# A change to a kernel

A Trainium2 kernel in Tile. Each change is traced through the code before it is run; then its result is given, and at the end why.

## The inputs

From the reference program:

~~~python
D_MODEL = 1024
BATCH = 1
SEQ = 256
DEPTH = 2
REL_BUCKETS = 32
REL_MAX_EXACT = 16
REL_MAX_DIST = 128
ATTN_HEADS = 8
GLA_HEADS = 4
GLA_DK = 64
GLA_DV = 128
GLA_RANK = 16
GLA_TAU = 16.0
GLA_CHUNK = 64
SWA_HEADS = ATTN_HEADS
SWA_KV_HEADS = 2
SWA_DH = 64
SWA_WINDOW = 128
MOBA_HEADS = ATTN_HEADS
MOBA_KV_HEADS = 2
MOBA_DH = 128
MOBA_BLOCK = 256
MOBA_TOPK = 3
MOBA_Q_CHUNK = 32
EPS = 1e-6
A_WIDTH = GLA_HEADS * GLA_DV
B_WIDTH = SWA_HEADS * SWA_DH
C_WIDTH = MOBA_HEADS * MOBA_DH
EVEN_WIDTH = A_WIDTH + B_WIDTH
EVEN_SPLITS = (GLA_HEADS * GLA_DK, GLA_HEADS * GLA_DK, A_WIDTH, GLA_RANK, A_WIDTH,
               B_WIDTH, SWA_KV_HEADS * SWA_DH, SWA_KV_HEADS * SWA_DH, B_WIDTH)
EVEN_COLS = 2832
ODD_SPLITS = (C_WIDTH, MOBA_KV_HEADS * MOBA_DH, MOBA_KV_HEADS * MOBA_DH, C_WIDTH)
ODD_COLS = 2560
N_EVEN = (DEPTH + 1) // 2
N_ODD = DEPTH // 2
PLE_DIM = 256
N_EVEN_2 = (DEPTH + 1) // 2
N_ODD_2 = DEPTH // 2
DA_HEADS = 4
DA_HEAD_DIM = 64
ROPE_THETA = 500000.0
def setup_inputs(seed=0):
    out = dict(first_inputs(seed))
    for name, value in second_inputs(seed + 1).items():
        if name != "x":
            out[name + "_2"] = value
    for name, value in third_inputs(seed + 2).items():
        if name != "x":
            out[name + "_3"] = value
    return out
def setup_inputs(seed=0):
    import zlib
    import numpy as np
    out = dict(_drawn_inputs(seed))
    spreads = {}
    factors = {'c_ln_b_2': 2.748,
     'attn_norm_g_3': 2.7,
     'mla_q_norm_g_3': 8.0,
     'mla_kv_norm_g_3': 8.0,
     'ffn_norm_g_3': 4.087,
     'final_norm_g_3': 2.979}
    for name, (base, spread) in spreads.items():
        noise = np.random.default_rng([zlib.crc32(name.encode()), seed]).standard_normal(out[name].shape)
        drawn = base * np.exp(spread * noise) if base else spread * noise
        out[name] = jnp.asarray(drawn.astype(out[name].dtype))
    for name, factor in factors.items():
        out[name] = (out[name] * factor).astype(out[name].dtype)
    return out
~~~

## The kernel

This version passes the check below. Parts that the changes do not touch are left out, as marked.

~~~python
import math
from contextlib import ExitStack, contextmanager
import numpy as np
import concourse.bass as bass
import concourse.tile as tile
from concourse import mybir
F32 = mybir.dt.float32
F32R = mybir.dt.float32r
I32 = mybir.dt.int32
U32 = mybir.dt.uint32
AF = mybir.ActivationFunctionType
ALU = mybir.AluOpType
AX = mybir.AxisListType
PSUM = bass.MemoryType.PSUM
DRAM = bass.MemoryType.DRAM
P = 128
D = 1024
NEG = -1.0e30
FF = 2816
NE = 8
EPS = 1e-6
PK_SPEC = [
    ("norm_gain0", 8), ("norm_gain1", 8), ("ln_mix0", 8), ("ln_mix1", 8), ("ln_ffn0", 8),
    ("ln_ffn1", 8), ("ln_ple0", 8), ("ln_ple1", 8), ("final_gain", 8), ("final_norm_2", 8), ("attn_norm", 8), ("ffn_norm", 8),
    ("gla_gain", 1), ("subln", 1), ("mla_q_norm", 2), ("mla_kv_norm", 1), ("gla_b_up", 2),
    ("conv_w", 12), ("b_s", 8), ("sinks", 8), ("lam", 256), ("rel_bias", 8), ("w_up", 256),
    ("router", 64),
]
PK_OFF = {}
_o = 0
for _n, _w in PK_SPEC:
    PK_OFF[_n] = (_o, _w)
    _o += _w
PK_W = _o
def pack_params(I):
    pk = np.zeros((P, PK_W), np.float32)
    def put(name, a):
        o, w = PK_OFF[name]
        assert a.shape[1] == w, name
        pk[:a.shape[0], o:o + w] = a
    def cols(v):
        return np.asarray(v, np.float32).reshape(-1, P).T
    for i in range(2):
        put(f"norm_gain{i}", cols(I["norm_gain"][i]))
        put(f"ln_mix{i}", cols(I["ln_mix_2"][i]))
        put(f"ln_ple{i}", cols(I["ln_ple_2"][i]))
        put(f"ln_ffn{i}", cols(I["ln_ffn_2"][i]))
    put("final_gain", cols(I["final_gain"]))
    put("final_norm_2", cols(I["final_norm_2"]))
    put("attn_norm", cols(I["attn_norm_g_3"][0]))
    put("ffn_norm", cols(I["ffn_norm_g_3"][0]))
    put("gla_gain", cols(I["gla_norm_gain"][0]))
    put("subln", cols(I["a_subln_2"][0]))
    put("mla_q_norm", cols(I["mla_q_norm_g_3"][0]))
    put("mla_kv_norm", cols(I["mla_kv_norm_g_3"][0]))
    put("gla_b_up", cols(I["gla_b_up"][0]))
    put("conv_w", I["a_conv_w_2"][0].reshape(4, P, 3).transpose(1, 0, 2).reshape(P, 12))
    put("b_s", I["c_b_s_2"][0].T)
    put("sinks", np.broadcast_to(I["swa_sinks"][0][None], (P, 8)))
    put("lam", np.broadcast_to(I["a_lambda_2"][0].reshape(1, 256), (P, 256)))
    put("rel_bias", I["rel_bias"])
    put("w_up", I["gla_w_up"][0])
    put("router", I["router_w_2"][0].reshape(8, P, 8).transpose(1, 0, 2).reshape(P, 64))
    return pk
def host_layout(I):
    return {
        "final_gain": I["final_gain"].reshape(1, D),
        "final_norm_2": I["final_norm_2"].reshape(1, D),
        "final_norm_g_3": I["final_norm_g_3"].reshape(1, D),
        "ln_ffn1": I["ln_ffn_2"][1:2],
        "c_ln_g_2": I["c_ln_g_2"].reshape(1, D),
        "c_ln_b_2": I["c_ln_b_2"].reshape(1, D),
        "c_w_sT": np.ascontiguousarray(I["c_w_s_2"][0].transpose(2, 0, 1)),
        "positions_2": np.ascontiguousarray(I["positions_2"].reshape(2, P).T),
    }
def t5_bucket(n):
    n = np.maximum(n, 0)
    nf = np.maximum(n, 1).astype(np.float32)
    large = 16 + (np.log(nf / np.float32(16)) / np.float32(math.log(8.0)) * np.float32(16)).astype(np.int32)
    large = np.minimum(large, 31)
    return np.where(n < 16, n, large)
CONSTS = {
    "ck": [("ident", 128), ("caus", 256), ("ones", 128), ("invf", 8)],
    "ce": [("gmask", 512), ("bd", 128), ("swap64", 128)],
    "cr": [("bk_onehot", 384), ("bk_mask", 384), ("wmask", 256)],
# ... lines 86 to 89 left out
C_OFF, C_W = {}, {}
# ... lines 91 to 96 left out
def constants():
    f = np.float32
    p = np.arange(P)
    C = {g: np.zeros((P, w), f) for g, w in C_W.items()}
    def put(name, a):
        g, o, w = C_OFF[name]
        C[g][:a.shape[0], o:o + w] = a
# ... lines 104 to 143 left out
    return C
class NextX:
    def __init__(s, k, g, row, tag, width, off):
        s.k, s.row, s.off = k, row, off
        s.pair = k.x_pair(tag, [P, 8, width])
        s.ssq = k.ts(8)
        if row is None:
            s.g = g
        else:
            s.grow = k.bcast(row)
            s.g = k.ts(8)
            k.nc.vector.tensor_tensor(out=s.g, in0=k.p(row), in1=g, op=ALU.mult)
    def half(s, i):
        k, nc, h = s.k, s.k.nc, s.k.h
        for cp in (2 * i, 2 * i + 1):
            ps = k.mm([P, 2, 256])
            for c in range(2):
                for t in range(2):
                    nc.tensor.transpose(ps[:, c, t * P:(t + 1) * P], h[:, t, (2 * cp + c) * P:(2 * cp + c + 1) * P], k.ident)
            for c in range(2):
                j = 2 * cp + c
                k.split_ps(s.pair[0][:, j, s.off:s.off + 256], s.pair[1][:, j, s.off:s.off + 256], ps[:, c], s.g[:, j:j + 1])
        cs = slice(512 * i, 512 * i + 512)
        for t in range(2):
            junk = k.t2([P, 512])
            nc.scalar.activation(junk, h[:, t, cs], AF.Square, accum_out=s.ssq[:, 2 * i + t:2 * i + t + 1])
            if s.row is not None:
                junk = k.t2([P, 512])
                nc.vector.tensor_tensor(out=junk, in0=h[:, t, cs], in1=s.grow[:, cs], op=ALU.mult)
                nc.scalar.activation(junk, junk, AF.Square, accum_out=s.ssq[:, 4 + 2 * i + t:5 + 2 * i + t])
    def end(s):
        k, nc = s.k, s.k.nc
        n = 2 if s.row is None else 4
        sq = s.ssq[:, :2 * n].rearrange("p (a b c) -> p a b c", b=2, c=2)
        m = k.ts(n)
        ms = k.ts(2) if s.row is None else k.cp.tile([P, 2], F32, name=k.nm("cp_"))
        mv = m.rearrange("p (a c) -> p a c", c=2)
        nc.vector.tensor_tensor(out=mv, in0=sq[:, :, 0], in1=sq[:, :, 1], op=ALU.add)
        nc.vector.tensor_scalar(ms, m[:, 0:2], 1.0 / D, EPS, op0=ALU.mult, op1=ALU.add)
        if s.row is None:
            s.r = k.rsqrt(ms, 2)
            return
        m2 = k.ts(2)
        nc.vector.tensor_scalar(m2, ms, EPS, None, op0=ALU.mult)
        for t in range(2):
            nc.vector.scalar_tensor_tensor(m2[:, t:t + 1], m[:, 2 + t:3 + t], 1.0 / D, m2[:, t:t + 1], op0=ALU.mult, op1=ALU.add)
        s.r = k.rsqrt(m2, 2)
        s.ms = ms
    def settle(s):
        k, nc, h = s.k, s.k.nc, s.k.h
        r1, grow = k.rsqrt(s.ms, 2), k.bcast(s.row)
        for t in range(2):
            nc.vector.scalar_tensor_tensor(h[:, t], h[:, t], r1[:, t:t + 1], grow, op0=ALU.mult, op1=ALU.mult)
class Last:
    def __init__(s, k):
        s.k = k
        s.ssq = k.ts(4)
        s.grow = k.bcast("final_norm_g_3")
    def half(s, i):
        k, nc, h = s.k, s.k.nc, s.k.h
        cs = slice(512 * i, 512 * i + 512)
        for t in range(2):
            junk = k.t2([P, 512])
            nc.scalar.activation(junk, h[:, t, cs], AF.Square, accum_out=s.ssq[:, 2 * i + t:2 * i + t + 1])
            nc.gpsimd.tensor_tensor(out=h[:, t, cs], in0=h[:, t, cs], in1=s.grow[:, cs], op=ALU.mult)
    def end(s):
        k, nc, h = s.k, s.k.nc, s.k.h
        ms = k.ts(2)
        nc.vector.tensor_tensor(out=ms, in0=s.ssq[:, 0:2], in1=s.ssq[:, 2:4], op=ALU.add)
        nc.vector.tensor_scalar(ms, ms, 1.0 / D, EPS, op0=ALU.mult, op1=ALU.add)
        r = k.rsqrt(ms, 2)
        out = k.A["out"].rearrange("(t p) d -> p t d", p=P)
        for i in range(2):
            cs = slice(512 * i, 512 * i + 512)
            for t in range(2):
                if t == 0:
                    nc.scalar.activation(h[:, t, cs], h[:, t, cs], AF.Copy, scale=r[:, t:t + 1])
                else:
                    nc.vector.tensor_scalar(h[:, t, cs], h[:, t, cs], r[:, t:t + 1], None, op0=ALU.mult)
                nc.sync.dma_start(out[:, t, cs], h[:, t, cs])
class RouterX:
    def __init__(s, k):
        s.k = k
        s.xT, s.hg = k.t8([P, 8, 256]), k.t8([P, 2, D])
        s.ssq = k.ts(4)
        s.grow = k.bcast("ln_ffn1")
        s.lg = k.mm([P, 2, 8])
        s.N = [a.rearrange("p a b -> p (a b)").rearrange("p (t d) -> p t d", t=2) for a in k.x_pair("X", [P, 8, 256])]
    def half(s, i):
        k, nc, h = s.k, s.k.nc, s.k.h
        g, rw = k.p("ln_ffn1"), k.p("router")
        for cp in (2 * i, 2 * i + 1):
            ps = k.mm([P, 2, 256])
            for c in range(2):
                for t in range(2):
                    nc.tensor.transpose(ps[:, c, t * P:(t + 1) * P], h[:, t, (2 * cp + c) * P:(2 * cp + c + 1) * P], k.ident)
            for c in range(2):
                j = 2 * cp + c
                if c == 0:
                    nc.scalar.activation(s.xT[:, j], ps[:, c], AF.Copy, scale=g[:, j:j + 1])
                else:
                    nc.vector.tensor_scalar(s.xT[:, j], ps[:, c], g[:, j:j + 1], None, op0=ALU.mult)
        for j in range(4 * i, 4 * i + 4):
            for t in range(2):
                nc.tensor.matmul(s.lg[:, t], lhsT=s.xT[:, j, t * P:(t + 1) * P], rhs=rw[:, 8 * j:8 * j + 8],
                                 start=(j == 0 and t == 0), stop=(j == 7), skip_group_check=True)
        cs = slice(512 * i, 512 * i + 512)
        for t in range(2):
            nc.gpsimd.tensor_tensor(out=s.hg[:, t, cs], in0=h[:, t, cs], in1=s.grow[:, cs], op=ALU.mult)
            k.split_sb(s.N[0][:, t, cs], s.N[1][:, t, cs], s.hg[:, t, cs])
            junk = k.t2([P, 512])
            nc.scalar.activation(junk, h[:, t, cs], AF.Square, accum_out=s.ssq[:, 2 * i + t:2 * i + t + 1])
    def end(s):
        k = s.k
        s.L = k.sm16()
        k.nc.vector.tensor_copy(s.L, s.lg)
class Spare:
    def __init__(s, k):
        s.k, s.n = k, 0
    def tile(s, shape, dt, tag, name):
        if s.n % 2 == 0:
            s.t = s.k.xp.tile([P, 2 * D], F32, tag="Y" + "hl"[s.n // 2 % 2], name=name)
        s.n += 1
        return s.t[:, :D] if s.n % 2 else s.t[:, D:]
class K:
    UE = 1056
    def __init__(s, ctx, tc, A):
        s.tc, s.nc, s.A = tc, tc.nc, A
        pool = lambda name, bufs, **kw: ctx.enter_context(tc.tile_pool(name=name, bufs=bufs, **kw))
        nc = s.nc
        s.n = 0
        s.cp = pool("cp", 1)
        s.NR, s.NH = 8, 4
        s.wr, s.wh, s.wl = pool("wr", s.NR), pool("wh", s.NH), pool("wl", s.NH)
        s.xp = pool("xp", 1)
        s.sm = pool("sm", 48)
        s.dp = pool("dp", 1, space=DRAM)
        s.ct = {}
        s.h = s.cp.tile([P, 2, D], F32, name="h")
        x = A["x"].rearrange("(t p) d -> p t d", p=P)
        ck = s.cp.tile([P, C_W["ck"]], F32, name="ck")
        s.ct["ck"] = ck
        nc.sync.dma_start(ck[:, :P], A["ck"][:, :P])
        for t in range(2):
            nc.sync.dma_start(s.h[:, t], x[:, t])
        s.pk = s.cp.tile([P, PK_W], F32, name="pk")
        nc.sync.dma_start(s.pk, A["pk"])
        nc.sync.dma_start(ck[:, P:], A["ck"][:, P:])
        s.ident = s.c("ident")
    @contextmanager
    def phase(s, name, b8=0, b4=0, b2=0, b1=0, raw=0, hl=0, ring=None, ps=(("mm", 4), ("acc", 2), ("fil", 2)), extra=()):
        with ExitStack() as st:
            pool = lambda nm, bufs, **kw: st.enter_context(
                s.tc.tile_pool(name=f"{name}_{nm}", bufs=bufs, reuse_waits="tile", **kw))
            s.b8 = pool("b8", b8) if b8 else None
            s.b4 = pool("b4", b4) if b4 else None
            s.b2 = pool("b2", b2) if b2 else None
            s.b1 = pool("b1", b1) if b1 else None
            s.one = pool("one", 1)
            mk = lambda base, n, nm, m: [base] * n + ([pool(nm, m)] * m if m else [])
            s.raws, s.his, s.los = mk(s.wr, s.NR, "xr", raw), mk(s.wh, s.NH, "xh", hl), mk(s.wl, s.NH, "xl", hl)
            if ring is not None:
                s.raws = s.raws + [ring[0]] * ring[1]
            s.nraw = s.nhl = 0
            s.psp = {t: pool(f"ps_{t}", n, space=PSUM) for t, n in ps}
            yield
    def consts(s, g):
        s.ct[g] = s.one.tile([P, C_W[g]], F32, name=s.nm(g))
        s.nc.sync.dma_start(s.ct[g], s.A[g])
    def c(s, name):
        g, o, w = C_OFF[name]
        return s.ct[g][:, o:o + w]
    def p(s, name):
        o, w = PK_OFF[name]
        return s.pk[:, o:o + w]
    def nm(s, b):
        s.n += 1
        return f"{b}{s.n}"
    def t8(s, shape, dt=F32):
        return s.b8.tile(shape, dt, tag="b8", name=s.nm("b8_"))
    def t4(s, shape, dt=F32):
        return s.b4.tile(shape, dt, tag="b4", name=s.nm("b4_"))
    def t2(s, shape, dt=F32):
        return s.b2.tile(shape, dt, tag="b2", name=s.nm("b2_"))
    def t1(s, shape, dt=F32):
        return s.one.tile(shape, dt, name=s.nm("one_"))
    def t1p(s, shape, dt=F32):
        return s.b1.tile(shape, dt, tag="b1", name=s.nm("b1_"))
    def ts(s, n=8, dt=F32):
        return s.sm.tile([P, n], dt, tag="sm", name=s.nm("sm_"))
    def sm16(s):
        return s.cp.tile([P, 2, 8], F32, name=s.nm("cp_"))
    def ps(s, tag, shape=(P, 512)):
        return s.psp[tag].tile(list(shape), F32, tag=tag, name=s.nm(tag))
    def mm(s, shape=(P, 512)):
        return s.ps("mm", shape)
    def acc(s, shape=(P, 512)):
        return s.ps("acc", shape)
    def x_pair(s, tag, shape):
        return tuple(s.xp.tile(shape, F32R, tag=f"{tag}{q}", name=s.nm(f"{tag}{q}_")) for q in "hl")
    def load(s, srcs, kper, n):
        m = kper * n
        raw = s.raws[s.nraw % len(s.raws)].tile([P, s.UE], F32, tag="raw", name=s.nm("raw"))
        s.nraw += 1
        v, o = raw[:, :m].rearrange("p (k n) -> p k n", k=kper), 0
        for src in srcs if isinstance(srcs, tuple) else (srcs,):
            w = src.shape[1]
            s.nc.sync.dma_start(v[:, :, o:o + w], src.rearrange("(k p) n -> p k n", p=P))
            o += w
        return raw, kper, n
    def split(s, raw, kper, n, pad=0):
        nc = s.nc
        m = kper * n
        i = s.nhl % len(s.his)
        s.nhl += 1
        hi = s.his[i].tile([P, s.UE], F32R, tag="hi", name=s.nm("hi"))
        lo = s.los[i].tile([P, s.UE], F32R, tag="lo", name=s.nm("lo"))
        if pad:
            nc.gpsimd.memset(hi[:, m:m + pad].bitcast(F32), 0.0)
            nc.gpsimd.memset(lo[:, m:m + pad].bitcast(F32), 0.0)
        nc.scalar.copy(hi[:, :m], raw[:, :m])
        nc.vector.tensor_tensor(out=lo[:, :m], in0=raw[:, :m], in1=hi[:, :m].bitcast(F32), op=ALU.subtract)
        if pad:
            return hi[:, :m + pad], lo[:, :m + pad]
        v = lambda t: t[:, :m].rearrange("p (k n) -> p k n", k=kper)
        return v(hi), v(lo)
    def pieces(s, W, k0, kc, c0, n):
        kper = max(1, min(kc, s.UE // n))
        return [(k, W[(k0 + k) * P:(k0 + min(k + kper, kc)) * P, c0:c0 + n], min(kper, kc - k)) for k in range(0, kc, kper)]
    def units(s, W, k0, kc, c0, n, pre=()):
        for i, (k, src, kp) in enumerate(s.pieces(W, k0, kc, c0, n)):
            raw = pre[i] if i < len(pre) else s.load(src, kp, n)
            hi, lo = s.split(*raw)
            for j in range(kp):
                yield k + j, hi[:, j], lo[:, j]
    def mm3(s, out, lh, ll, rh, rl, start, stop, skip=False):
        nc = s.nc
        nc.tensor.matmul(out, lhsT=lh, rhs=rh, start=start, stop=False, skip_group_check=skip)
        nc.tensor.matmul(out, lhsT=ll, rhs=rh, start=False, stop=False, skip_group_check=skip)
        nc.tensor.matmul(out, lhsT=lh, rhs=rl, start=False, stop=stop, skip_group_check=skip)
    def TS(s, W, kc, c0, n, xs, toks, outs, pre=()):
        xh, xl = xs
        for k, hi, lo in s.units(W, 0, kc, c0, n, pre):
            for i, o in enumerate(toks):
                s.mm3(outs[i], xh[:, k, o:o + P], xl[:, k, o:o + P], hi, lo, k == 0, k == kc - 1)
    def WS_mm(s, blocks, k, kc, hi, lo, xs, tok0, ntok, started):
        for o, co, bank in blocks:
            st = bank not in started
            started.add(bank)
            s.mm3(o, hi[:, co:co + P], lo[:, co:co + P], xs[0][:, k, tok0:tok0 + ntok], xs[1][:, k, tok0:tok0 + ntok],
                  st, k == kc - 1, True)
    def WS(s, W, kc, c0, n, xs, nblk, tok0=0, ntok=256, tag="fil"):
        per = 2 if ntok <= 256 else 1
        banks = [s.ps(tag, [P, 2, 256] if per == 2 else [P, ntok]) for _ in range(-(-nblk // per))]
        blocks = [(banks[j // per][:, j % per] if per == 2 else banks[j], j * P, j // per) for j in range(nblk)]
        started = set()
        for k, hi, lo in s.units(W, 0, kc, c0, n):
            s.WS_mm(blocks, k, kc, hi, lo, xs, tok0, ntok, started)
        return banks
    def rsqrt(s, ms, n, rows=P):
# ... lines 404 to 418 left out
        return y
    def next_x(s, g, row=None, tag="X", width=256, off=0):
        return NextX(s, g, row, tag, width, off)
    def split_ps(s, hi, lo, ps, scale):
        nc = s.nc
        if scale is None:
            nc.scalar.copy(hi, ps)
            nc.vector.tensor_tensor(out=lo, in0=ps, in1=hi.bitcast(F32), op=ALU.subtract)
        else:
            nc.scalar.activation(hi, ps, AF.Copy, scale=scale)
            nc.vector.scalar_tensor_tensor(lo, ps, scale, hi.bitcast(F32), op0=ALU.mult, op1=ALU.subtract)
    def split_sb(s, hi, lo, x):
        s.nc.scalar.copy(hi, x)
        s.nc.gpsimd.tensor_tensor(out=lo, in0=x, in1=hi.bitcast(F32), op=ALU.subtract)
    def spread(s, r, out=None):
        nc = s.nc
        dg, rb = s.t1([P, 2, P]), s.t1([P, 256]) if out is None else out
        ps = s.mm([P, 2, P])
        for t in range(2):
            nc.vector.tensor_scalar(dg[:, t], s.ident, r[:, t:t + 1], None, op0=ALU.mult)
        for t in range(2):
            nc.tensor.matmul(ps[:, t], lhsT=s.c("ones"), rhs=dg[:, t], start=(t == 0), stop=True, skip_group_check=True)
        nc.scalar.copy(rb, ps.rearrange("p a b -> p (a b)"))
        return rb
    def bc(s, rb, n=2):
        return rb[:, None, :].to_broadcast([P, n, rb.shape[1]])
    def bcast(s, name):
        t = s.t4([P, D])
        s.nc.sync.dma_start(t, s.A[name].to_broadcast([P, D]))
        return t
    def out_proj(s, W, ys, h, nx, tags=("fil", "acc")):
        for nb in range(2):
            o = [s.ps(tags[nb]) for _ in range(2)]
            s.TS(W, 8, nb * 512, 512, ys, [0, P], o)
            cs = slice(nb * 512, (nb + 1) * 512)
            for t in range(2):
                s.nc.vector.tensor_tensor(out=h[:, t, cs], in0=o[t], in1=h[:, t, cs], op=ALU.add)
            nx.half(nb)
        nx.end()
    def evac(s, i, out, ps):
        if i % 2 == 0:
            s.nc.scalar.copy(out, ps)
        else:
            s.nc.vector.tensor_copy(out, ps)
    def probs(s, q, k, add, heads, init, st, ns=(128, 256)):
        nc = s.nc
        mx, neg, sm = st
        E = [s.t2([P, 2, n]) for n in ns]
        c0 = 2 * heads[0]
# ... lines 468 to 483 left out
    def stats(s, nh):
        return [s.t1([P, 2 * nh]) for _ in range(3)]
    def probs_T(s, E0, E1, h):
        pt = s.mm([P, 3, 128])
        s.nc.tensor.transpose(pt[:, 0], E0, s.ident)
        s.nc.tensor.transpose(pt[:, 1], E1[:, :128], s.ident)
        s.nc.tensor.transpose(pt[:, 2], E1[:, 128:], s.ident)
        PT = s.t2([P, 3, 128])
        s.evac(h, PT, pt)
        return PT
    def ahead(s, n, first, second, depth=2):
        got = [first(i) for i in range(min(depth, n))]
        for i in range(n):
            if i + depth < n:
                got.append(first(i + depth))
            second(i, got[i])
    def attend(s, q, k, v, add, init, st, O, meta=None):
        nc = s.nc
        m = 0 if meta is None else 16
        def first(j):
            E = s.probs(q, k, add, (2 * j, 2 * j + 1), init, st, (128 + m, 256 + m))
            if m:
                for t in range(2):
                    nc.gpsimd.tensor_copy(meta[:, t, 2 * j:2 * j + 2], E[t][:, :, :m])
            return E
        def second(j, E):
            PT = [s.probs_T(E[0][:, i, m:], E[1][:, i, m:], i) for i in range(2)]
            for i in range(2):
                h = 2 * j + i
                nc.tensor.matmul(O[0][:, h], lhsT=PT[i][:, 0], rhs=v(h, 0), start=(h == 0), stop=False, skip_group_check=True)
                nc.tensor.matmul(O[1][:, h], lhsT=PT[i][:, 1], rhs=v(h, 0), start=(h == 0), stop=False, skip_group_check=True)
                nc.tensor.matmul(O[1][:, h], lhsT=PT[i][:, 2], rhs=v(h, 1), start=False, stop=False, skip_group_check=True)
        s.ahead(4, first, second)
    def by_head(s, r, t):
        return r.rearrange("p (j t i) -> p j t i", t=2, i=2)[:, :, t][:, :, :, None].to_broadcast([P, 4, 2, 64])
# ... lines 519 to 539 left out
    def tok_to_T(s, x, nblk, gain, Y, y0):
        for j in range(0, nblk, 2):
            ps = s.mm([P, 2, 256])
            for c in range(2):
                for t in range(2):
                    s.nc.tensor.transpose(ps[:, c, t * P:(t + 1) * P], x[:, t, (j + c) * P:(j + c + 1) * P], s.ident)
            s.split_ps(Y[0][:, y0 + j:y0 + j + 2], Y[1][:, y0 + j:y0 + j + 2], ps, gain)
    def rel_tables(s, Bm, Bs):
        nc = s.nc
        cr = s.t4([P, C_W["cr"]])
        s.ct["cr"] = cr
        nc.sync.dma_start(cr, s.A["cr"])
        ps = s.mm()
        nc.tensor.matmul(ps[:8, :384], lhsT=s.p("rel_bias")[:32, :8], rhs=s.c("bk_onehot")[:32], start=True, stop=True)
        rows = s.t2([8, 384])
        nc.vector.tensor_tensor(out=rows, in0=ps[:8, :384], in1=s.c("bk_mask")[:8], op=ALU.add)
        d0, d1 = s.dp.tile([8, 384], F32, name="relrows"), s.dp.tile([P, 8, 384], F32, name="relskew")
        nc.sync.dma_start(d0, rows)
        a = d0[:]
        nc.sync.dma_start(d1, bass.AP(tensor=a.tensor, offset=a.offset, ap=[[0, P], [384, 8], [1, 384]]))
        a = d1[:]
        nc.sync.dma_start(Bm, bass.AP(tensor=a.tensor, offset=a.offset + 127, ap=[[3071, P], [384, 8], [1, 256]]))
        nc.gpsimd.tensor_tensor(out=Bs, in0=Bm, in1=s.c("wmask")[:, None, :].to_broadcast([P, 8, 256]), op=ALU.add)
    def first_x(s, *a, **kw):
        if getattr(s, "x", None) is None:
            s.x = s.next_x(*a, **kw)
            s.x.half(0)
            s.x.half(1)
            s.x.end()
    def block1(s):
        with s.phase("b1", b8=4, b4=7, b2=12):
            s.first_x(s.p("norm_gain0"))
            s.even()
            s.odd()
    def even(s):
        nc, A = s.nc, s.A
        h = s.h
        W = A["w_in_even"][0]
        X = s.x.pair
        ad = s.mm()
        ag = [s.acc(), s.acc()]
        for k, hi, lo in s.units(W, 0, 8, 1024, 528):
            s.mm3(ad[:, :256], hi[:, :P], lo[:, :P], X[0][:, k], X[1][:, k], k == 0, k == 7)
            for t in range(2):
                s.mm3(ag[t], X[0][:, k, t * P:(t + 1) * P], X[1][:, k, t * P:(t + 1) * P], hi[:, 16:], lo[:, 16:], k == 0, k == 7)
        r = s.x.r
        rb = s.spread(r)
        s.consts("ce")
        adT = s.t2([P, 256])
        nc.vector.tensor_tensor(out=adT, in0=ad[:, :256], in1=rb, op=ALU.mult)
        rh = s.t1([P, 2])
        nc.vector.tensor_scalar(rh, r, 0.5, None, op0=ALU.mult)
        def gate(ps):
            g = s.t4([P, 2, 512])
            for t in range(2):
                nc.scalar.activation(g[:, t], ps[t], AF.Tanh, scale=rh[:, t:t + 1])
                nc.vector.scalar_tensor_tensor(g[:, t], g[:, t], 1.0, ps[t], op0=ALU.add, op1=ALU.mult)
            return g
# ... lines 598 to 663 left out
        S = s.t8([P, 2, 4, 256])
# ... lines 665 to 697 left out
        Y = s.x_pair("Y", [P, 8, 256])
        og = s.head_norm(ops, sg, rh)
        st = s.stats(8)
        O = [s.acc([P, 8, 64]) for _ in range(2)]
        half = lambda h_: slice(h_ % 2 * 64, h_ % 2 * 64 + 64)
# ... lines 703 to 728 left out
    def odd(s):
        nc, A = s.nc, s.A
        h = s.h
        W = A["w_in_odd"][0]
        X, r = s.x.pair, s.x.r
        kps, vp = s.mm([P, 2, 256]), s.acc([P, 2, 256])
        for k, hi, lo in s.units(W, 0, 8, 1024, 512):
            s.WS_mm([(kps[:, 0], 0, 0), (kps[:, 1], P, 0)], k, 8, hi, lo, X, 0, 256, set([0]) if k else set())
            for t in range(2):
                s.mm3(vp[:, t], X[0][:, k, t * P:(t + 1) * P], X[1][:, k, t * P:(t + 1) * P], hi[:, 256:], lo[:, 256:], k == 0 and t == 0, k == 7, True)
        rb = s.spread(r)
        kT, cv = s.t2([P, 2, 256]), s.t2([P, 2, 256])
        nc.vector.tensor_tensor(out=kT, in0=kps, in1=s.bc(rb), op=ALU.mult)
        for t in range(2):
            nc.scalar.activation(cv[:, t], vp[:, t], AF.Copy, scale=r[:, t:t + 1])
        qT = s.t8([P, 8, 256])
        for pn in range(2):
            for i, b in enumerate(s.WS(W, 8, pn * 512, 512, X, 4)):
                j = pn * 4 + 2 * i
                nc.vector.scalar_tensor_tensor(qT[:, j:j + 2], b, 128 ** -0.5, s.bc(rb), op0=ALU.mult, op1=ALU.mult)
        oT = s.t8([P, 8, 256])
        st = s.stats(8)
        rs = s.t1([P, 16])
        def first(j):
            return s.probs(lambda h_, t: qT[:, h_, t * P:(t + 1) * P], lambda h_, n: kT[:, h_ // 4, :n],
                           lambda h_, t: s.Bm[:, h_, 128 * (1 - t):], (2 * j, 2 * j + 1), lambda h_, t: -3.0e38, st)
        def second(j, E):
            nc.vector.reciprocal(rs[:, 4 * j:4 * j + 4], st[2][:, 4 * j:4 * j + 4])
            for t in range(2):
                for i in range(2):
                    c = 4 * j + 2 * t + i
                    if t == 0:
                        nc.scalar.activation(E[t][:, i], E[t][:, i], AF.Copy, scale=rs[:, c:c + 1])
                    else:
                        nc.vector.tensor_scalar(E[t][:, i], E[t][:, i], rs[:, c:c + 1], None, op0=ALU.mult)
            PT = [s.probs_T(E[0][:, i], E[1][:, i], i) for i in range(2)]
            o = s.acc([P, 2, 256])
            for i in range(2):
                vv = lambda c: cv[:, c, j // 2 * 128:j // 2 * 128 + 128]
                nc.tensor.matmul(o[:, i], lhsT=vv(0), rhs=PT[i][:, 0:2], start=(i == 0), stop=False, skip_group_check=True)
                nc.tensor.matmul(o[:, i, 128:], lhsT=vv(1), rhs=PT[i][:, 2], start=False, stop=True, skip_group_check=True)
            nc.scalar.activation(oT[:, 2 * j:2 * j + 2], o, AF.Copy, scale=0.5)
        s.ahead(4, first, second)
        gT = s.t8([P, 8, 256])
        for pn in range(2):
            for i, b in enumerate(s.WS(W, 8, 1536 + pn * 512, 512, X, 4)):
                g = gT[:, pn * 4 + 2 * i:pn * 4 + 2 * i + 2]
                nc.vector.tensor_tensor(out=g, in0=b, in1=s.bc(rb), op=ALU.mult)
                th = s.t2([P, 2, 256])
                nc.scalar.activation(th, g, AF.Tanh, scale=0.5)
                nc.vector.scalar_tensor_tensor(g, th, 1.0, g, op0=ALU.add, op1=ALU.mult)
        Y = s.x_pair("Y", [P, 8, 256])
        for i in range(4):
            cs = slice(2 * i, 2 * i + 2)
            nc.vector.tensor_tensor(out=oT[:, cs], in0=oT[:, cs], in1=gT[:, cs], op=ALU.mult)
            s.split_sb(Y[0][:, cs], Y[1][:, cs], oT[:, cs])
        s.x = s.next_x(s.p("ln_mix0"), "final_gain")
        s.out_proj(A["w_out_odd"][0], Y, h, s.x)
    def ffn(s, x, w1, w3, w2, h, nx, filler=None):
        nc = s.nc
        o = [[s.acc(), s.acc()] for _ in range(2)]
        pend = rb = None
        nblocks = FF // P
        groups = [(0, 2)] + [(g, 4) for g in range(2, nblocks, 4)]
        def second(g0, nblk, hp):
            end = g0 + nblk == nblocks
            us = s.units(w2, g0, nblk, 0, D)
            for group in ([list(us)] if end else [[u] for u in us]):
                for nb in range(2):
                    cs = slice(nb * 512, (nb + 1) * 512)
                    for k, hi, lo in group:
                        for t in range(2):
                            s.mm3(o[t][nb], hp[0][:, k, t * P:(t + 1) * P], hp[1][:, k, t * P:(t + 1) * P],
                                  hi[:, cs], lo[:, cs], g0 + k == 0, g0 + k == nblocks - 1)
                    if end:
                        for t in range(2):
                            nc.vector.scalar_tensor_tensor(h[:, t, cs], o[t][nb], x.r[:, t:t + 1], h[:, t, cs], op0=ALU.mult, op1=ALU.add)
                        nx.half(nb)
        for g0, nblk in groups:
            a = s.WS(w1, 8, g0 * P, nblk * P, x.pair, nblk, tag="mm")
            b = s.WS(w3, 8, g0 * P, nblk * P, x.pair, nblk, tag="mm")
            if rb is None:
                rb = s.spread(x.r)
                if filler is not None:
                    filler()
            hp = [s.t4([P, 4, 256], F32R) for _ in range(2)]
            for i in range(nblk // 2):
                sl, hd = s.t2([P, 2, 256]), s.t2([P, 2, 256])
                nc.vector.tensor_tensor(out=sl, in0=a[i], in1=s.bc(rb), op=ALU.mult)
# ... lines 818 to 823 left out
        second(*pend)
        nx.end()
    def ple_in(s, i, pool):
        pin = s.t2([P, 2, 256])
        s.nc.sync.dma_start(pin, s.A["p_2"][i, 0].rearrange("(t p) d -> p t d", p=P))
        pT = [pool([P, 2, 256], F32R) for _ in range(2)]
        s.tok_to_T(pin, 2, None, pT, 0)
        return pT
    def ple_pre(s, i, pT, pp, tag, nbs=(0, 1)):
        for nb in nbs:
            o = [s.ps(tag), s.ps(tag)]
            s.TS(s.A["ple_proj_2"][i], 2, nb * 512, 512, pT, [0, P], o)
            for t in range(2):
                s.evac(t, pp[:, t, nb * 512:(nb + 1) * 512], o[t])
    def ple(s, i, x, pp, nx, pre=((), ()), tags=("acc", "acc")):
        nc, A = s.nc, s.A
        h = s.h
        for nb in range(2):
            o = [s.ps(tags[nb]), s.ps(tags[nb])]
            s.TS(A["ple_gate_2"][i], 8, nb * 512, 512, x.pair, [0, P], o, pre[nb])
            cs = slice(nb * 512, (nb + 1) * 512)
            for t in range(2):
                g = s.t2([P, 512])
                nc.scalar.activation(g, o[t], AF.Sigmoid, scale=x.r[:, t:t + 1])
                nc.vector.tensor_tensor(out=g, in0=g, in1=pp[:, t, cs], op=ALU.mult)
                nc.vector.tensor_tensor(out=h[:, t, cs], in0=h[:, t, cs], in1=g, op=ALU.add)
            nx.half(nb)
        nx.end()
    def trig(s):
        nc = s.nc
        pi_ = s.t1([P, 2], I32)
        nc.sync.dma_start(pi_, s.A["positions_2"])
        pf = s.ts(2)
        nc.vector.tensor_copy(pf, pi_)
        ang, k, t, sn, cs = (s.t1([P, 16]) for _ in range(5))
# ... lines 859 to 863 left out
        for bits in (5, 13, 21, None):
            part = rest if bits is None else math.floor(rest * 2 ** bits) / 2 ** bits
            rest -= part
            nc.vector.scalar_tensor_tensor(ang, k, -part, ang, op0=ALU.mult, op1=ALU.add)
        nc.vector.tensor_scalar(ang, ang, 3.1415925, -3.1415925, op0=ALU.min, op1=ALU.max)
        nc.scalar.activation(sn, ang, AF.Sin)
# ... lines 870 to 873 left out
    def c0(s):
        nc, A = s.nc, s.A
        h = s.h
        W = A["a_w_in_2"][0]
        s.first_x(s.p("ln_mix0"), "final_gain")
        X, r = s.x.pair, s.x.r
        sn, cs = s.trig()
        lam, la, sub8 = s.ts(2), s.t1([P, 1]), s.t1([P, 1])
# ... lines 882 to 926 left out
        half = lambda m: slice(m % 2 * 64, m % 2 * 64 + 64)
        def first(hh):
            return s.probs(lambda m, t: qT[half(m), m // 2, t * P:(t + 1) * P], lambda m, n: kT[half(m), m // 2, :n],
                           lambda m, t: s.c("caus")[:, 128 * (1 - t):], (2 * hh, 2 * hh + 1), lambda m, t: -3.0e38, st)
        def second(hh, E):
# ... lines 932 to 938 left out
            PT = s.probs_T(E[0][:, 0], E[1][:, 0], hh)
# ... lines 940 to 945 left out
        Y = s.x_pair("Y", [P, 8, 256])
# ... lines 947 to 969 left out
    def block2a(s):
        with s.tc.tile_pool(name="b2a_pp", bufs=1) as ppp:
            pp = ppp.tile([P, 2, D], F32, name="pp")
            with s.phase("c0", b8=1, b4=9, b2=12):
                pT = s.ple_in(0, lambda shape, dt: ppp.tile(shape, dt, name=s.nm("pT")))
                s.c0()
                s.ple_pre(0, pT, pp, "acc", (0,))
            with s.phase("ffn0", b4=6, b2=8, raw=4, hl=2, ps=(("mm", 4), ("acc", 4))):
                nx = s.next_x(s.p("ln_ple0"), tag="Y")
                s.ffn(s.x, s.A["ffn_w1_2"][0], s.A["ffn_w3_2"][0], s.A["ffn_w2_2"][0], s.h, nx, lambda: s.ple_pre(0, pT, pp, "mm", (1,)))
                s.x = s.next_x(s.p("ln_mix1"))
                s.ple(0, nx, pp, s.x)
    def block2b(s):
        with s.tc.tile_pool(name="b2b_xr", bufs=9) as ring, s.tc.tile_pool(name="b2b_pp", bufs=1) as ppp:
            pp = ppp.tile([P, 2, D], F32, name="pp")
            with s.phase("gm", b8=2, b4=4, b2=4, ring=(ring, 9)):
                pT = s.ple_in(1, lambda shape, dt: ppp.tile(shape, dt, name=s.nm("pT")))
# ... lines 987 to 994 left out
    def gm(s, pT, pp):
        nc, A = s.nc, s.A
# ... lines 997 to 1000 left out
        W = A["c_w_in_2"][0]
# ... lines 1002 to 1029 left out
        Y = s.x_pair("Y", [P, 8, 256])
# ... lines 1031 to 1046 left out
        nc, A, tc = s.nc, s.A, s.tc
# ... lines 1048 to 1098 left out
        pre = [[s.load(src, kp, 512) for _, src, kp in s.pieces(w, 0, 8, nb * 512, 512)] for nb in range(2)]
# ... lines 1100 to 1110 left out
    def experts(s, N, rR, pos, Am, gt, rest=None):
        X, slots = s.gather(N, pos, Am, 0)
        if rest is not None:
            rest()
        pend = None
        for e in range(NE):
            nxt = []
            r, GT = slots(rR)
            pend = s.expert(e, X, r, GT, gt, pend, (lambda e=e: nxt.append(s.gather(N, pos, Am, e + 1))) if e + 1 < NE else None)
            if nxt:
                X, slots = nxt[0]
        pend[1](pend[0]())
    def gather(s, N, pos, Am, e):
        nc = s.nc
        G = s.t1p([P, 256], F32R)
# ... lines 1126 to 1128 left out
        X = [s.t4([P, 8, 128], F32R) for _ in range(2)]
# ... lines 1130 to 1136 left out
        def slots(rR):
            ps, r, GT = s.mm([P, 258]), s.ts(1), s.t1p([P, 256], F32R)
            for t in range(2):
                nc.tensor.transpose(ps[:, t * P:(t + 1) * P], G[:, t * P:(t + 1) * P].bitcast(F32), s.ident)
            for t in range(2):
                nc.tensor.matmul(ps[:, 256:258], lhsT=G[:, t * P:(t + 1) * P], rhs=rR[:, t], start=(t == 0), stop=(t == 1), skip_group_check=True)
            nc.vector.tensor_reduce(r, ps[:, 256:258], axis=AX.X, op=ALU.add)
            nc.scalar.copy(GT, ps[:, :256])
            return r, GT
        return X, slots
    def expert(s, e, X, r, GT, gt, prev, mid):
        nc, A, h = s.nc, s.A, s.h
# ... lines 1149 to 1151 left out
        def turn(nblk, hd):
            ps = s.mm([P, 4, 128])
            for c in range(nblk):
                nc.tensor.transpose(ps[:, c], hd[:, c * P:(c + 1) * P], s.ident)
            hp = [s.t2([P, 4, 128], F32R) for _ in range(2)]
            s.split_ps(hp[0][:, :nblk], hp[1][:, :nblk], ps[:, :nblk], None)
            return hp
# ... lines 1159 to 1191 left out
        return pend
    def rope_T(s, ps, ct, st, perm, out, scale=1.0):
        nc = s.nc
        m, n = ps.shape[1], ps.shape[2]
        a, b = s.t2([P, m, n]), s.t2([P, m, n])
        bc = lambda x: x[:, None, :].to_broadcast([P, m, n])
        nc.vector.scalar_tensor_tensor(b, ps, scale, bc(st), op0=ALU.mult, op1=ALU.mult)
        nc.vector.scalar_tensor_tensor(a, ps, scale, bc(ct), op0=ALU.mult, op1=ALU.mult)
        o = s.mm([P, m, n])
        nc.tensor.matmul(o, lhsT=perm, rhs=b, start=True, stop=True)
        nc.vector.tensor_tensor(out=out, in0=a, in1=o, op=ALU.add)
    def rope_tok(s, e, x, c, sn, outs=None):
        rows, g, half = x.shape[0], x.shape[1], x.shape[2] // 2
        xv = x.rearrange("p g (a d) -> p g a d", a=2)
        tt = s.t2([P, 2, g, 2, half])
        xc, xs = (tt[:rows, q] for q in range(2))
        for z, u in ((xc, c), (xs, sn)):
            e.tensor_tensor(out=z, in0=xv, in1=u[:, :, None, :].to_broadcast([rows, g, 2, half]), op=ALU.mult)
        for o in outs or (x,):
            e.tensor_tensor(out=o[:, :, :half], in0=xc[:, :, 0], in1=xs[:, :, 1], op=ALU.subtract)
            e.tensor_tensor(out=o[:, :, half:], in0=xc[:, :, 1], in1=xs[:, :, 0], op=ALU.add)
    def attn3(s, q, k, V, Vm, add, Y, y0):
        nc = s.nc
# ... lines 1215 to 1219 left out
        O = [s.acc([P, 8, 64]) for _ in range(2)]
# ... lines 1221 to 1229 left out
        for t in range(2):
            nc.tensor.matmul(O[t], lhsT=mT[:, t], rhs=Vb, start=False, stop=True, skip_group_check=True)
            nc.vector.tensor_tensor(out=og[:, t].rearrange("p (j i d) -> p j i d", i=2, d=64),
                                    in0=O[t].rearrange("p (j i) d -> p j i d", i=2), in1=s.by_head(r, t), op=ALU.mult)
        s.tok_to_T(og, 4, None, Y, y0)
    def block3(s):
        with s.phase("b3", b8=3, b4=7, b2=10):
            s.mix3()
        with s.phase("ffn3", b4=6, b2=8, raw=5, hl=3, ps=(("mm", 4), ("acc", 4))):
            s.ffn(s.x, s.A["w_gate_3"][0], s.A["w_up_3"][0], s.A["w_down_3"][0], s.h, Last(s))
    def x3(s):
        nc, A = s.nc, s.A
        s.x = s.next_x(s.p("attn_norm"), "final_norm_2", width=272, off=16)
        X = s.x.pair
        mt = s.t4([16, D])
        nc.sync.dma_start(mt, A["meta_tokens_3"])
        mq, ssq, ms = s.t4([16, D]), s.ts(1), s.ts(1)
        nc.scalar.activation(mq, mt, AF.Square, accum_out=ssq[:16])
        nc.vector.tensor_scalar(ms[:16], ssq[:16], 1.0 / D, EPS, op0=ALU.mult, op1=ALU.add)
        rm = s.rsqrt(ms[:16], 1, 16)
        nc.vector.tensor_scalar(mt, mt, rm, None, op0=ALU.mult)
        mps = s.mm([P, 8, 16])
        for k in range(8):
            nc.tensor.transpose(mps[:, k], mt[:, k * P:(k + 1) * P], s.ident[:16, :16])
        mg = s.t2([P, 8, 16])
        nc.vector.tensor_tensor(out=mg, in0=mps, in1=s.p("attn_norm")[:, :, None].to_broadcast([P, 8, 16]), op=ALU.mult)
        s.split_sb(X[0][:, :, 0:16], X[1][:, :, 0:16], mg)
    def mix3(s):
        nc, A = s.nc, s.A
        h = s.h
        s.consts("c3")
        W = A["w_in_3"][0]
        c3 = s.c
        TOK = [0, 16, 144]
        if getattr(s, "x", None) is None:
            s.x3()
            s.x.half(0)
            s.x.half(1)
            s.x.end()
        X, r = s.x.pair, s.x.r
        f, fm = [s.ps("fil", [P, 488]) for _ in range(2)], s.mm([16, 224])
        for k in range(0, 8, 2):
            rows = slice(k * P, (k + 2) * P)
            hi, lo = s.split(*s.load((W[rows, 0:416], W[rows, 2464:2536]), 2, 488))
            for i in range(2):
                kk = k + i
                for t in range(2):
                    o = TOK[1 + t]
                    s.mm3(f[t], X[0][:, kk, o:o + P], X[1][:, kk, o:o + P], hi[:, i], lo[:, i], kk == 0, kk == 7)
                s.mm3(fm, X[0][:, kk, :16], X[1][:, kk, :16], hi[:, i, 256:480], lo[:, i, 256:480], kk == 0, kk == 7)
        rb = s.t1([P, 272])
        nc.gpsimd.memset(rb[:, :16], 1.0)
# ... lines 1282 to 1285 left out
        Y = s.x_pair("Y", [P, 8, 256])
# ... lines 1287 to 1368 left out
        (_, hi, lo), = s.units(A["w_ukv_3"][0], 0, 1, 0, 1024)
# ... lines 1370 to 1420 left out
        half = lambda h_: slice(h_ % 2 * 64, h_ % 2 * 64 + 64)
# ... lines 1422 to 1425 left out
def build(tc, A, phases):
    with ExitStack() as ctx:
        k = K(ctx, tc, A)
        for ph in phases:
            getattr(k, ph)()
PHASES = ("block1", "block2a", "block2b", "block3")
DIRECT = ("w_in_even", "w_out_even", "w_in_odd", "w_out_odd", "p_2", "a_w_in_2", "a_w_out_2", "ffn_w1_2", "ffn_w3_2",
          "ffn_w2_2", "c_w_in_2", "c_w_out_2", "moe_w1_2", "moe_w3_2", "moe_w2_2", "ple_gate_2", "ple_proj_2",
          "meta_tokens_3", "w_in_3", "w_uq_3", "w_ukv_3", "w_o_3", "w_gate_3", "w_up_3", "w_down_3")
def kernel(**inputs):
    import concourse.bacc as _bacc
    from concourse.bass_utils import run_bass_kernel_spmd as _run
    I = {k: np.asarray(v) for k, v in inputs.items()}
# ... lines 1439 to 1444 left out
    arrays, A = {}, {}
    for name, a in host.items():
        a = np.ascontiguousarray(a)
        arrays[f"in_{name}_dram"] = a
        A[name] = nc.dram_tensor(f"in_{name}_dram", a.shape, mybir.dt.from_np(a.dtype), kind="ExternalInput").ap()
    A["out"] = nc.dram_tensor("out_0_dram", (256, D), F32, kind="ExternalOutput").ap()
# ... lines 1451 to 1455 left out
~~~

## The check

Each version is built for the chip and then run in the instruction-level simulator with its race detector on. The run must end, and the outputs must be finite and agree with the reference within bounds. A version can fail by a data race, a semaphore race, a deadlock, NaN or inf, wrong values, a read of memory that it has not written, or a refusal by the build. The simulator fills memory that was never written with NaN and refuses most reads of bytes that still belong to an earlier tile. Tile gives a tile its slot at its first write; tiles of one tag take their slots in the order in which the code first writes them, while other ready work may be reordered; a deadlock over slots is found when the kernel is built.

## Change 1, to the kernel above

~~~diff
--- before.py
+++ after.py
@@ -32,6 +32,7 @@
     PK_OFF[_n] = (_o, _w)
     _o += _w
 PK_W = _o
+PK_1 = PK_OFF["lam"][0]
 def pack_params(I):
     pk = np.zeros((P, PK_W), np.float32)
     def put(name, a):
@@ -153,7 +154,7 @@
             s.grow = k.bcast(row)
             s.g = k.ts(8)
             k.nc.vector.tensor_tensor(out=s.g, in0=k.p(row), in1=g, op=ALU.mult)
-    def half(s, i):
+    def half(s, i, squares=True):
         k, nc, h = s.k, s.k.nc, s.k.h
         for cp in (2 * i, 2 * i + 1):
             ps = k.mm([P, 2, 256])
@@ -163,6 +164,10 @@
             for c in range(2):
                 j = 2 * cp + c
                 k.split_ps(s.pair[0][:, j, s.off:s.off + 256], s.pair[1][:, j, s.off:s.off + 256], ps[:, c], s.g[:, j:j + 1])
+        if squares:
+            s.squares(i)
+    def squares(s, i):
+        k, nc, h = s.k, s.k.nc, s.k.h
         cs = slice(512 * i, 512 * i + 512)
         for t in range(2):
             junk = k.t2([P, 512])
@@ -284,12 +289,18 @@
         ck = s.cp.tile([P, C_W["ck"]], F32, name="ck")
         s.ct["ck"] = ck
         nc.sync.dma_start(ck[:, :P], A["ck"][:, :P])
-        for t in range(2):
-            nc.sync.dma_start(s.h[:, t], x[:, t])
+        for i in range(2):
+            for t in range(2):
+                nc.sync.dma_start(s.h[:, t, 512 * i:512 * i + 512], x[:, t, 512 * i:512 * i + 512])
         s.pk = s.cp.tile([P, PK_W], F32, name="pk")
-        nc.sync.dma_start(s.pk, A["pk"])
-        nc.sync.dma_start(ck[:, P:], A["ck"][:, P:])
+        nc.sync.dma_start(s.pk[:, :PK_1], A["pk"][:, :PK_1])
         s.ident = s.c("ident")
+        s.later = True
+    def tables(s):
+        if s.later:
+            s.nc.sync.dma_start(s.ct["ck"][:, P:], s.A["ck"][:, P:])
+            s.nc.sync.dma_start(s.pk[:, PK_1:], s.A["pk"][:, PK_1:])
+            s.later = False
     @contextmanager
     def phase(s, name, b8=0, b4=0, b2=0, b1=0, raw=0, hl=0, ring=None, ps=(("mm", 4), ("acc", 2), ("fil", 2)), extra=()):
         with ExitStack() as st:
@@ -371,11 +382,13 @@
         kper = max(1, min(kc, s.UE // n))
         return [(k, W[(k0 + k) * P:(k0 + min(k + kper, kc)) * P, c0:c0 + n], min(kper, kc - k)) for k in range(0, kc, kper)]
     def units(s, W, k0, kc, c0, n, pre=()):
+        for part in s.parts(W, k0, kc, c0, n, pre):
+            yield from part
+    def parts(s, W, k0, kc, c0, n, pre=()):
         for i, (k, src, kp) in enumerate(s.pieces(W, k0, kc, c0, n)):
             raw = pre[i] if i < len(pre) else s.load(src, kp, n)
             hi, lo = s.split(*raw)
-            for j in range(kp):
-                yield k + j, hi[:, j], lo[:, j]
+            yield [(k + j, hi[:, j], lo[:, j]) for j in range(kp)]
     def mm3(s, out, lh, ll, rh, rl, start, stop, skip=False):
         nc = s.nc
         nc.tensor.matmul(out, lhsT=lh, rhs=rh, start=start, stop=False, skip_group_check=skip)
@@ -383,9 +396,10 @@
         nc.tensor.matmul(out, lhsT=lh, rhs=rl, start=False, stop=stop, skip_group_check=skip)
     def TS(s, W, kc, c0, n, xs, toks, outs, pre=()):
         xh, xl = xs
-        for k, hi, lo in s.units(W, 0, kc, c0, n, pre):
+        for part in s.parts(W, 0, kc, c0, n, pre):
             for i, o in enumerate(toks):
-                s.mm3(outs[i], xh[:, k, o:o + P], xl[:, k, o:o + P], hi, lo, k == 0, k == kc - 1)
+                for k, hi, lo in part:
+                    s.mm3(outs[i], xh[:, k, o:o + P], xl[:, k, o:o + P], hi, lo, k == 0, k == kc - 1)
     def WS_mm(s, blocks, k, kc, hi, lo, xs, tok0, ntok, started):
         for o, co, bank in blocks:
             st = bank not in started
@@ -566,9 +580,12 @@
             s.x.half(0)
             s.x.half(1)
             s.x.end()
+            s.tables()
     def block1(s):
         with s.phase("b1", b8=4, b4=7, b2=12):
-            s.first_x(s.p("norm_gain0"))
+            s.x = s.next_x(s.p("norm_gain0"))
+            s.x.half(0, False)
+            s.x.half(1, False)
             s.even()
             s.odd()
     def even(s):
@@ -582,6 +599,10 @@
             s.mm3(ad[:, :256], hi[:, :P], lo[:, :P], X[0][:, k], X[1][:, k], k == 0, k == 7)
             for t in range(2):
                 s.mm3(ag[t], X[0][:, k, t * P:(t + 1) * P], X[1][:, k, t * P:(t + 1) * P], hi[:, 16:], lo[:, 16:], k == 0, k == 7)
+        s.tables()
+        for i in range(2):
+            s.x.squares(i)
+        s.x.end()
         r = s.x.r
         rb = s.spread(r)
         s.consts("ce")
@@ -796,13 +817,13 @@
             for group in ([list(us)] if end else [[u] for u in us]):
                 for nb in range(2):
                     cs = slice(nb * 512, (nb + 1) * 512)
-                    for k, hi, lo in group:
-                        for t in range(2):
+                    for t in range(2):
+                        for k, hi, lo in group:
                             s.mm3(o[t][nb], hp[0][:, k, t * P:(t + 1) * P], hp[1][:, k, t * P:(t + 1) * P],
                                   hi[:, cs], lo[:, cs], g0 + k == 0, g0 + k == nblocks - 1)
+                        if end:
+                            nc.vector.scalar_tensor_tensor(h[:, t, cs], o[t][nb], x.r[:, t:t + 1], h[:, t, cs], op0=ALU.mult, op1=ALU.add)
                     if end:
-                        for t in range(2):
-                            nc.vector.scalar_tensor_tensor(h[:, t, cs], o[t][nb], x.r[:, t:t + 1], h[:, t, cs], op0=ALU.mult, op1=ALU.add)
                         nx.half(nb)
         for g0, nblk in groups:
             a = s.WS(w1, 8, g0 * P, nblk * P, x.pair, nblk, tag="mm")
@@ -1262,6 +1283,7 @@
         c3 = s.c
         TOK = [0, 16, 144]
         if getattr(s, "x", None) is None:
+            s.tables()
             s.x3()
             s.x.half(0)
             s.x.half(1)
~~~

### Trace

1. The diff, in order.
 - `PK_1 = PK_OFF["lam"][0]`: a new column index into the packed tile.
 - `NextX.half` gains `squares=True`; the Square loop moves to a method `squares(i)` (reads `h`, writes `ssq` and `b2` junk).
 - `K.__init__`: `h` loads in four DMAs instead of two; `pk` loads only `[:, :PK_1]`; `ck[:, P:]` is not loaded there; `s.later = True`.
 - `tables()`: loads `ck[:, P:]` and `pk[:, PK_1:]` once.
 - `units` now flattens `parts`, which yields a list per weight piece.
 - `TS`: `toks` becomes the outer loop inside a piece, k the inner (PSUM `outs`).
 - `first_x` calls `tables()`; `block1` builds `s.x` directly and calls `half(i, False)`.
 - `even`: `tables()`, two `squares`, `end()` after the first matmul loop.
 - `ffn.second`: t outside k, with the residual add after each t.
 - `mix3`: `tables()` in the branch taken when `x` is None.

2. The index. The first twelve entries of 8 give 96; `gla_gain` 1, `subln` 1, `mla_q_norm` 2, `mla_kv_norm` 1 and `gla_b_up` 2 give 103; `conv_w` 12 gives 115; `b_s` 8 gives 123; `sinks` 8 gives 131. So `PK_1` = 131, and 256 + 8 + 256 + 64 = 584 columns follow, `PK_W` = 715. The two DMAs cover 0..130 and 131..714 with neither gap nor overlap. `ck` is 128 + 256 + 128 + 8 = 520 wide, split at 128; `ident` is exactly columns 0..127.

3. Question: is any late column read before `tables()`? `PHASES` begins with `block1`. Its printed body runs `next_x(s.p("norm_gain0"))`, columns 0..7, inside the early DMA. With `row` None there is no `bcast` and no product of gains. `half(0, False)` and `half(1, False)` read `h`, `k.ident` and `s.g`. In `even`, the loop over `units` reads weights and `X` only. Then comes `s.tables()`, before `end()`, before `spread` (which reads `s.c("ones")`), and before all left-out lines of `even`, where the users of `w_up` or `rel_bias` would have to sit. The body of `rsqrt` is left out, but `end()` is its first caller and also stands after `tables()`. The write therefore precedes every late-column read in program order, and Tile derives the waits from tile accesses. Closed by the position of `s.tables()`.

4. Question: can the late DMA collide with reads of the same tiles? `ck[:, P:]` is disjoint from the `ident` bytes that the transposes read, and `pk[:, 131:]` is disjoint from `norm_gain0`. Both tiles are in `cp`, one allocation each, never recycled. `later` becomes False, so a second call does nothing. Nothing unordered overlaps.

5. The `h` loads. For i = 0, t = 0 the columns are 0..511; i = 0, t = 1 the same of the second half; i = 1 takes 512..1023. The destination `s.h[:, t, ...]` and the source `x[:, t, ...]` have the same `[128, 512]` shape. All 2 × 1024 columns are written once. The Trainium skill says that DMAs complete in no fixed order between themselves, and these four need none; readers wait on the ones they use.

6. The deferred squares. `half(i, False)` still writes `pair[:, j]` for j = 0..3, then 4..7. After the matmuls, `squares(0)` writes `ssq` columns 0 and 1, and `squares(1)` writes 2 and 3. With n = 2, `end` reads `ssq[:, :4]`: all four written. `sq[:, :, 0]` and `sq[:, :, 1]` under "p (a b c)", b = 2, c = 2, give `[P, 1, 2]` each with a = 1; the columns paired are (0, 2) and (1, 3), one pair per t, as written. `h` is not written between load and these reads in the printed code; the `out_proj` adds come later and are ordered after the reads. In `squares`, `k, nc, h` are rebound, `cs` is local. The parameter `squares` hides nothing, since the method is reached as `s.squares`.

7. Question: is a slot cycle created? `junk` takes four `b2` slots out of 12, each with only its ACT write, so each is released without further work. `ssq`, `m`, `ms` are the same `sm` tiles in the same first-write order, as nothing between them uses that tag. For PSUM: the two halves first write four `mm` banks, then `ad` takes one as a transpose bank is released; `ag` holds both `acc`. `squares` and the printed part of `end` take no PSUM; `spread` takes another of the four `mm` banks while `ad` is held. `ag` waits for `gate`, which waits for `r`, which waits for `squares` on ACT; those need only `h`. `ACT` work ahead of them is the splits, which feed the matmuls and need nothing from `r`. No cycle.

8. The weight ring there: n = 528 gives `kper` = 1056 // 528 = 2, so four loads into eight `wr` slots ahead of the `tables` DMAs. No load waits for anything that comes after `tables`.

9. `parts` and `units`. Piece order, `load`, `split` and the yielded `(k + j, hi[:, j], lo[:, j])` are the same; the next piece is still split only when the consumer asks for it. The one-item unpack for `w_ukv_3` (n = 1024, kc = 1) gets exactly one tuple. `pre` passes through by index.

10. `TS`. With kc = 8, n = 512: `kper` = 2, four parts. First part, i = 0: k = 0 starts, k = 1 adds to `outs[0]`; then i = 1 does the same in `outs[1]`. A middle part k = 4, 5 adds; the last, k = 7, stops. In the printed callers `outs` are separate 512-float tiles, one 2 KiB bank each, so a start flag in one clears no bits of the other. The skill's PSUM page says a `first_mm` clears the whole bank over the written quadrants; each bank here gets one, at its k = 0, before every other write of its sum. Only the interleaving changed.

11. `ffn.second`. For non-final groups each `group` holds one unit, so the order over nb, t is unchanged. The final group is (18, 4): units k = 0..3 give g0 + k = 18..21, with the stop at 21. `list(us)` keeps four hi/lo pairs live, and `kper` = 1056 // 1024 = 1; there are NH + `hl` = 4 + 2 or 4 + 3 slots. For each nb, t = 0 finishes k = 21, then the vector add reads `o[0][nb]` while TensorE writes `o[1][nb]`, another `acc` tile and thus another bank. Question: does the add read an unfinished sum? It comes after the four mm3 calls for that t, so the stop matmul precedes it. `nx.half(nb)` comes after both t, so both rows of `h` are updated, also for `Last`, whose own signature is unchanged. Earlier groups start `o` at g0 + k = 0 only.

12. Other callers. `out_proj`, `ffn` and `ple` call `nx.half(nb)` with one argument, so squares stay in place there. `first_x` and `mix3` skip their branches because `s.x` exists after `block1`; either branch would call `tables()` as well. `first_x` calls it after `end`, which matters only when a later block runs alone. No engine or memory assignment of an instruction changed, and no new tile was added.

13. Weighing. No fault follows from the printed code. The riskiest new access is the late load of `ones`, `w_up`, `rel_bias` and the rest; `s.tables()` before `s.x.end()` in `even` closes it. The remainder of doubt lies in left-out lines of `even`, `rsqrt` and some `TS` callers. The forecast is that the version passes.

Verdict before the run: it passes the check (chance of passing: 94 in 100).

### Result

The version passed the check.

## Why change 1 passed

A near version produced NaN or inf:

~~~text
NonfiniteError: dt.float32@h_75_set+1024:[[2048, 128], [1, 512]]_acted has 1 nonfinite elements, 0.00152587890625%
~~~

From that version to this one:

~~~diff
--- before.py
+++ after.py
@@ -824,4 +824,5 @@
                         if end:
                             nc.vector.scalar_tensor_tensor(h[:, t, cs], o[t][nb], x.r[:, t:t + 1], h[:, t, cs], op0=ALU.mult, op1=ALU.add)
+                    if end:
                         nx.half(nb)
         for g0, nblk in groups:
~~~

The easiest place to break was the end of `second` in `ffn`. The residual add now sits under an `if end:` inside `for t`, so `nx.half(nb)`, left at its old indentation, would fall into the body of `for t`, outside that `if`. The added second `if end:`, level with `for t`, holds it to once per `nb`, in the last group, after both adds.

The near version lacks that line. The groups before the last cover 2 + 4 × 4 = 18 blocks, one unit each, so `half` runs 18 × 2 times per `nb`, and the last group adds 2: 38 calls instead of 1. `NextX.half` only recomputes its pair and sums, and its last call sees finished `h`. `Last.half` multiplies `h` by `s.grow` in place. `final_norm_g_3` carries the factor 2.979; that factor alone, 37 times over, is about 3.5e17, before the drawn gains and `h`. `Square` in fp32 overflows above about 1.8e19.

The message fits: offset 1024 with a row step of 2048 is `h[:, 1, 0:512]`, and 1 of 65,536 elements is the printed percentage. That the failing instruction is this `Square` in `Last.half` is likely; the message does not name it. The deciding rule comes from the code: an in-place scaling must run once.

On a chip. No chip run of this version is shown, and a pass in the simulator leaves that open.

The trace in hindsight. The forecast was right. Step 11 decided it: "`nx.half(nb)` comes after both t", with `Last` named. It did not quote the `if end:` that also keeps the call out of the earlier groups, nor say that `Last.half` scales in place, so the risk that the near version shows was only half closed.



Step 3 closed the left-out body of `rsqrt` by the position of `end()` after `tables()`, and step 13 still names `rsqrt`, the unseen lines of `even` and some unseen `TS` callers as doubts. The pass settles those doubts for the simulator only.

To carry over. When a loop interchange moves a guarded block inward, recount how often each call that kept its indentation now runs, and check whether that call changes its data in place, as `Last.half` does.
